# A change to a kernel

A Trainium2 kernel in Tile. Each change is traced through the code before it is run; then its result is given, and at the end why.

## The inputs

From the reference program:

~~~python
D_MODEL = 1024
BATCH = 1
SEQ = 256
DEPTH = 2
HEAD_DIM = 128
MOBA_HEADS = 4
RET_HEADS = 4
MOBA_BLOCK = 256
MOBA_TOPK = 3
MOBA_QCHUNK = 32
RET_CHUNK = 128
CONV_WIDTH = 3
PEER_HEADS = 8
PEER_NKEYS = 128
PEER_NEXPERTS = PEER_NKEYS * PEER_NKEYS
PEER_TOPK = 16
PEER_DKEY = 256
PEER_TOKCHUNK = 128
ROPE_THETA = 10000.0
EPS = 1e-6
N_EVEN = (DEPTH + 1) // 2
N_ODD = DEPTH // 2
MOBA_W = MOBA_HEADS * HEAD_DIM
RET_W = RET_HEADS * HEAD_DIM
EVEN_SPLITS = (MOBA_W, MOBA_W, MOBA_W, RET_W, RET_W, RET_W, RET_W)
EVEN_IN = sum(EVEN_SPLITS)
EVEN_OUT_IN = MOBA_W + RET_W
kernel_name = "moba_retention_shortconv_peer_hybrid"
_drawn_inputs = setup_inputs
def setup_inputs(seed: int = 0) -> dict:
    key = jax.random.key(seed)
    ks = jax.random.split(key, 16)
    f32 = jnp.float32
    nrm = lambda k, shape, sc: jax.random.normal(k, shape, f32) * sc
    return {
        "x": nrm(ks[0], (BATCH, SEQ, D_MODEL), 1.0),
        "norm_mix": 1.0 + nrm(ks[1], (DEPTH, D_MODEL), 0.02),
        "norm_ffn": 1.0 + nrm(ks[2], (DEPTH, D_MODEL), 0.02),
        "even_w_in": nrm(ks[3], (N_EVEN, D_MODEL, EVEN_IN), D_MODEL ** -0.5),
        "even_w_out": nrm(ks[4], (N_EVEN, EVEN_OUT_IN, D_MODEL), EVEN_OUT_IN ** -0.5),
        "odd_w_in": nrm(ks[5], (N_ODD, D_MODEL, 3 * D_MODEL), D_MODEL ** -0.5),
        "odd_conv": nrm(ks[6], (N_ODD, CONV_WIDTH, D_MODEL), CONV_WIDTH ** -0.5),
        "odd_w_out": nrm(ks[7], (N_ODD, D_MODEL, D_MODEL), D_MODEL ** -0.5),
        "peer_w_q": nrm(ks[8], (DEPTH, D_MODEL, PEER_HEADS * PEER_DKEY), D_MODEL ** -0.5),
        "peer_sub_keys": nrm(ks[9], (DEPTH, PEER_HEADS, 2, PEER_NKEYS, PEER_DKEY // 2), (PEER_DKEY // 2) ** -0.5),
        "peer_u": nrm(ks[10], (DEPTH, PEER_NEXPERTS, D_MODEL), D_MODEL ** -0.5),
        "peer_v": nrm(ks[11], (DEPTH, PEER_NEXPERTS, D_MODEL), 0.1),
        "final_norm": 1.0 + nrm(ks[12], (D_MODEL,), 0.02),
    }
def setup_inputs(seed=0):
    import zlib
    import numpy as np
    out = dict(_drawn_inputs(seed))
    spreads = {}
    factors = {'norm_ffn': 5.115, 'final_norm': 2.886}
    for name, (base, spread) in spreads.items():
        noise = np.random.default_rng([zlib.crc32(name.encode()), seed]).standard_normal(out[name].shape)
        drawn = base * np.exp(spread * noise) if base else spread * noise
        out[name] = __import__('jax').numpy.asarray(drawn.astype(out[name].dtype))
    for name, factor in factors.items():
        out[name] = (out[name] * factor).astype(out[name].dtype)
    return out
~~~

## The kernel

This version passes the check below. Parts that the changes do not touch are left out, as marked.

~~~python
from contextlib import ExitStack
import numpy as np
import concourse.bass as bass
import concourse.tile as tile
from concourse import mybir
from concourse._compat import with_exitstack
F32 = mybir.dt.float32
F32R = mybir.dt.float32r
BF16 = mybir.dt.bfloat16
F16 = mybir.dt.float16
U32 = mybir.dt.uint32
AF = mybir.ActivationFunctionType
OP = mybir.AluOpType
AX = mybir.AxisListType
PSUM = bass.MemoryType.PSUM
P = 128
S = 256
D = 1024
ND = D // P
# ... lines 20 to 24 left out
NK = 128
# ... lines 26 to 31 left out
TG = 96
TD = S - TG
STEPS = TG
SUB = 32
RAW = 8
ROWS = 2
MORE = 4
GT = 4
# ... lines 40 to 53 stand in the diff
C_ST = C_IO + P
# ... lines 55 to 61 stand in the diff
M_DEC = M_MASK + 3 * P
M_N = M_DEC + NH * 3 * P
def shape_constants():
    c = np.zeros((P, C_N), np.float32)
# ... lines 66 to 71 stand in the diff
    m = np.zeros((P, M_N), np.float32)
    half = HD // 2
    inv = (np.float32(10000.0) ** (-np.arange(half, dtype=np.float32) / np.float32(half))).astype(np.float32)
    ang = (np.arange(S, dtype=np.float32)[:, None] * inv[None, :]).astype(np.float32).astype(np.float64)
    cos = np.cos(ang)
    sin = np.sin(ang)
    cc = np.concatenate([cos, cos], axis=1).reshape(2, P, HD)
    ss = np.concatenate([-sin, sin], axis=1).reshape(2, P, HD)
    for th in range(2):
        m[:, M_COS + th * HD:M_COS + (th + 1) * HD] = cc[th]
        m[:, M_SIN + th * HD:M_SIN + (th + 1) * HD] = ss[th]
    idx = np.arange(P)
    diag = np.where(idx[None, :] <= idx[:, None], 0.0, -1.0e30)
    m[:, M_MASK:M_MASK + P] = diag
    m[:, M_MASK + 2 * P:M_MASK + 3 * P] = diag
    for h in range(NH):
        lg = np.log(1.0 - 2.0 ** (-5.0 - h))
        d0 = idx[None, :] - idx[:, None]
        dg = np.where(d0 >= 0, np.exp(lg * np.maximum(d0, 0)), 0.0) * SCALE
        off = np.exp(lg * (d0 + P)) * SCALE
# ... lines 92 to 96 left out
class Stream:
    SPLIT = 2
    def __init__(self, ctx, tc, srcs):
        self.nc = tc.nc
        self.srcs = srcs
        self.raw_pool = ctx.enter_context(tc.tile_pool(name="wraw", bufs=RAW))
        self.hi_pool = ctx.enter_context(tc.tile_pool(name="whi", bufs=3))
        self.lo_pool = ctx.enter_context(tc.tile_pool(name="wlo", bufs=3))
        self.more = None
        self.end = 0
        self.raw = {}
        self.part = {}
        self.nl = 0
        self.ns = 0
        self.nu = 0
    def _load(self):
        i = self.nl
        self.nl += 1
        t = self.raw_pool.tile([P, D], F32, tag="raw", name=f"raw{i}")
        src = self.srcs[i]
        (self.nc.scalar if len(src) > 2 and src[2] else self.nc.sync).dma_start(t, src[0])
        self.raw[i] = t
    def whole(self, i):
        return self.srcs[i][1] is None
    def _split(self):
        i = self.ns
        self.ns += 1
        if self.whole(i):
            return
        t = self.raw.pop(i)
        pools = self.more if i < self.end and (self.end - i) % 5 in self.deeper else (self.hi_pool, self.lo_pool)
        hi = pools[0].tile([P, D], F32R, tag="hi", name=f"hi{i}")
        lo = pools[1].tile([P, D], BF16, tag="lo", name=f"lo{i}")
        self.nc.scalar.copy(hi, t)
        eng = self.nc.gpsimd if self.srcs[i][1] else self.nc.vector
        eng.tensor_tensor(lo, t, hi.bitcast(F32), OP.subtract)
        self.part[i] = (hi, lo)
    def deep(self, pool, n, deeper):
        self.more = (pool, pool)
        self.deeper = deeper
        self.end = self.nu + n
    def depth(self):
        return self.SPLIT + (2 if self.ns < self.end else 0)
    def free(self, i):
        return i < 0 or (i < self.nu if self.whole(i) else i < self.ns)
    def ahead(self, extra=0):
        n = len(self.srcs)
        while True:
            if self.nl < n and self.free(self.nl - RAW):
                self._load()
            elif self.ns < min(n, self.nu + extra + self.depth()) and self.ns < self.nl:
# ... lines 148 to 150 left out
    def loads(self):
        while self.nl < len(self.srcs) and self.free(self.nl - RAW):
            self._load()
    def parts(self):
        self._split()
        self.loads()
    def next(self, ahead=True):
# ... lines 158 to 164 left out
        return self.part.pop(i)
@with_exitstack
def trunk_kernel(ctx, tc, x, small, cst, mcst, ew_in, ew_out, ow_in, ow_out, wq, keys, pu, pv, pun, gains, out):
# ... lines 168 to 170 left out
    gp = nc.gpsimd
    pe = nc.tensor
    pers = ctx.enter_context(tc.tile_pool(name="pers", bufs=1))
# ... lines 174 to 176 left out
    GORD = [0, 1, 3, 4, 2, 5, 6]
    srcs = []
    for g in GORD:
        srcs += [(ew_in[g * 4 + q], len(srcs) + q not in (0, 1, 2)) for q in range(4)]
    EC = [0, 1, 2, 3, 4, 5, 6, 7]
    srcs += [(ew_out[c], i % 2 == 0 and i < 6) for i, c in enumerate(EC)]
    def peer_srcs(l):
        r = [(wq[l, f], f not in (1, 2)) for f in range(NPAIR)]
        r += [(pu[l, i], None) for i in range(NK) if i not in PRE]
        r += [(pv[l, i], None, i % 2 == 1) for i in range(NK)]
# ... lines 187 to 189 left out
    srcs += [(ow_in[f], i > 1 and i % 2 == 1) for i, f in enumerate(OF)]
    srcs += [(ow_out[c], c % 2 == 0 and c < 6) for c in range(ND)]
    srcs += peer_srcs(1)
    h = pers.tile([P, 2, D], F32, tag="h", name="h")
    C = pers.tile([P, C_N], F32, tag="cst", name="cst")
    G = pers.tile([P, 8 * ND], F32, tag="small", name="small")
    ident = C[:, C_ID:C_ID + P]
    iota = C[:, C_IO:C_IO + P]
    Xb = pers.tile([P, ND, S], BF16, tag="xb", name="xb")
    XF = pers.tile([P, ND, TD], F32, tag="xf", name="xf")
# ... lines 200 to 202 left out
    st = Stream(ctx, tc, srcs)
# ... lines 204 to 213 left out
    def u_tile(A2, Ab, ps=None, ahead=True):
        hi, lo = st.next(ahead)
        if ps is None:
            ps = hid_tile(nm("hid"))
        def one(k, s_):
            pe.matmul(ps[:, :S], hi[:, k * P:(k + 1) * P], A2[:, k, s_, :], start=k == 0 and s_ == 0, stop=False)
# ... lines 220 to 225 left out
    def u_pair(A2, Ab, tail, pss=None):
        ws = [st.next(ahead=False) for _ in range(2)]
        pss = pss or [hid_tile(nm("hid")) for _ in range(2)]
        for k in range(ND):
            for s_ in range(2):
                for (hi, lo), ps in zip(ws, pss):
                    pe.matmul(ps[:, :S], hi[:, k * P:(k + 1) * P], A2[:, k, s_, :], start=k == 0 and s_ == 0,
                              stop=False)
            tail(k)
        for (hi, lo), ps in zip(ws, pss):
# ... lines 236 to 238 left out
    def v_mm(w, part, acc, th, col, first, last):
        hi, lo = w
        ah, al, ab = part
        t = slice(th * P, (th + 1) * P)
        c = slice(col * 512, (col + 1) * 512)
        return [
            lambda: pe.matmul(acc, ah[:, t], hi[:, c], start=first, stop=False),
            lambda: pe.matmul(acc, al[:, t], hi[:, c], start=False, stop=False),
            lambda: pe.matmul(acc, ab[:, t], lo[:, c], start=False, stop=last),
        ]
    def v_phase(n, part, each, norm):
        accs = [acc_tile(i, nm("acc")) for i in range(4)]
        for i in range(n - 2):
            each(i)
            w = st.next()
            p = part(i)
# ... lines 255 to 258 left out
        ws = [st.next(), st.next(ahead=False)]
        st.ahead(0)
        ps = [part(n - 2), part(n - 1)]
        for a in range(4):
            for j in range(2):
                run(v_mm(ws[j], ps[j], accs[a], a // 2, a % 2, False, j == 1))
                if a == 3 and j == 0:
                    norm.amid()
            v.tensor_tensor(h[:, a // 2, (a % 2) * 512:(a % 2 + 1) * 512], accs[a],
                            h[:, a // 2, (a % 2) * 512:(a % 2 + 1) * 512], OP.add)
            norm.done(a, accs[a])
    def rsqrt_of(pool, ssq, n, dim):
        ms = pool.tile([P, n], F32, tag="rs_ms", name=nm("ms"))
        y = pool.tile([P, n], F32, tag="rs_y", name=nm("y"))
        t = pool.tile([P, n], F32, tag="rs_t", name=nm("t"))
        v.tensor_scalar(ms, ssq, 1.0 / dim, EPS, op0=OP.mult, op1=OP.add)
        act.activation(t, ms, AF.Sqrt)
        v.reciprocal(y, t)
        v.tensor_tensor(t, y, y, OP.mult)
        v.tensor_tensor(t, t, ms, OP.mult)
# ... lines 279 to 285 stand in the diff
            pe.matmul(ps[:, :S], Z[:, :P], Z, start=True, stop=True)
    def new_x2():
        xv["x2"] = pers.tile([P, ND, 2, S], F32R, tag="x2", name=nm("x2"))
    class Sums:
        own = False
        def __init__(self):
            self.w = pers.tile([P, 2, 8], F32, tag="nw", name=nm("nw"))
        def table(self):
            act.activation(self.w[:, 0, 6:7], C[:, C_ONE:C_ONE + 1], AF.Sqrt)
        def square(self, a, junk):
            th, ch = a // 2, a % 2
            act.activation(junk, h[:, th, ch * 512:(ch + 1) * 512], AF.Square, accum_out=self.w[:, th, ch:ch + 1])
        def col(self, th, i):
            return self.w[:, th, i:i + 1]
        def scale(self, th):
            return self.col(th, 7)
        def mean0(self, th):
            v.tensor_scalar(self.col(th, 2), self.col(th, 0), 1.0 / D, EPS, op0=OP.mult, op1=OP.add)
        def root(self, th):
            act.activation(self.col(th, 3), self.col(th, 1), AF.Sqrt, scale=1.0 / D, bias=self.col(th, 2))
        def rstd(self, th):
            w = [self.col(th, i) for i in range(8)]
            v.scalar_tensor_tensor(w[5], w[1], 1.0 / D, w[2], op0=OP.mult, op1=OP.add)
            v.reciprocal(w[4], w[3])
            v.scalar_tensor_tensor(w[6], w[4], w[5], w[4], op0=OP.mult, op1=OP.mult)
            v.tensor_scalar(w[6], w[6], -0.5, 1.5, op0=OP.mult, op1=OP.add)
            v.tensor_tensor(w[7], w[4], w[6], OP.mult)
    class Norm(Sums):
        def __init__(self, gi):
            super().__init__()
            self.gi = gi
            self.ps = {}
        def warm(self):
            if self.gi in (1, 3):
                nc.sync.dma_start(XG[:, 1, :], gains[self.gi // 2])
            self.table()
        def turn(self, a):
            th, ch = a // 2, a % 2
            if th == 0:
                for j in range(2):
                    self.ps[ch, j] = acc_tile(j, nm("xt")) if ch else side_tile(nm("xt"))
            for k in range(4):
                kk = ch * 4 + k
                o = (k // 2 * 2 + th) * P
                pe.transpose(self.ps[ch, k % 2][:, o:o + P], h[:, th, kk * P:(kk + 1) * P], ident)
        def parts(self, ch, ks=range(4)):
            x2 = xv["x2"]
            for k in ks:
                kk = ch * 4 + k
                ps = self.ps[ch, k % 2][:, k // 2 * S:(k // 2 + 1) * S]
                gain = G[:, (3 + self.gi) * ND + kk:(3 + self.gi) * ND + kk + 1]
                act.activation(x2[:, kk, 0, :], ps, AF.Copy, scale=gain)
                v.scalar_tensor_tensor(x2[:, kk, 1, :], ps, gain, x2[:, kk, 0, :].bitcast(F32),
                                       op0=OP.mult, op1=OP.subtract)
                if k % 2:
                    gp.tensor_copy(Xb[:, kk - 1:kk + 1, :], x2[:, kk - 1:kk + 1, 0, :].bitcast(F32))
        def done(self, a, junk):
            if a == 1:
                self.turn(0)
            if a < 3:
                self.square(a, junk)
            if a == 1:
                self.mean0(0)
                self.root(0)
            if a == 2:
                self.turn(1)
                self.rstd(0)
                self.mean0(1)
                new_x2()
            if a == 3:
                self.parts(0, (2, 3))
                self.junk = junk
        def amid(self):
            self.turn(2)
            self.parts(0, (0, 1))
        def tail(self, k):
# ... lines 362 to 364 left out
            self.parts(1)
            self.square(3, self.junk)
            self.root(1)
            self.rstd(1)
            st.ahead(0)
        def first(self, junk):
# ... lines 371 to 373 left out
            self.parts(0, (0, 1))
            st._split()
            self.parts(0, (2, 3))
            st._split()
            self.parts(1)
            st._split()
            self.junk = junk
        def late(self, th):
            for a in (2 * th, 2 * th + 1):
                self.square(a, self.junk)
            self.mean0(th)
            self.root(th)
            self.rstd(th)
        def spread(self):
            ps = side_tile(nm("rb"))
            for th in range(2):
                pe.matmul(ps[:, th * P:(th + 1) * P], self.scale(th).to_broadcast([P, P]), ident, start=True, stop=True)
            return ps[:, :S]
        def rows(self):
            x2 = xv["x2"]
            def whole():
                v.tensor_tensor(XF, x2[:, :, 0, TG:].bitcast(F32), x2[:, :, 1, TG:].bitcast(F32), OP.add)
            def scaled():
                ps = self.spread()
                v.tensor_tensor(XF, XF, ps[:, None, TG:].to_broadcast([P, ND, TD]), OP.mult)
            def fetched():
                v.scalar_tensor_tensor(XG[:TG, 0, :], h[:TG, 0, :], self.scale(0)[:TG], XG[:TG, 1, :],
                                       op0=OP.mult, op1=OP.mult)
            def doubled():
                act.copy(XG[:TG, 1, :], XG[:TG, 0, :])
                for q in range(2):
                    gp.dma_start(XG[TG:, q, :], XG[q * SUB:(q + 1) * SUB, 0, :])
            return [fetched, doubled, whole, scaled]
    def back(fq, XT, th, ch):
        for b in range(4):
            pe.transpose(fq[:, b * P:(b + 1) * P], XT[:, ch * 4 + b, th * P:(th + 1) * P], ident)
    class Folded(Norm):
        def begin(self, XT, fold):
            st.parts()
            new_x2()
# ... lines 414 to 424 stand in the diff
        def ready(self, k):
            x2, XT = xv["x2"], self.XT
            gain = G[:, (3 + self.gi) * ND + k:(3 + self.gi) * ND + k + 1]
            act.activation(x2[:, k, 0, :], XT[:, k, :], AF.Copy, scale=gain)
            v.scalar_tensor_tensor(x2[:, k, 1, :], XT[:, k, :], gain, x2[:, k, 0, :].bitcast(F32),
                                   op0=OP.mult, op1=OP.subtract)
            if k % 2:
                gp.tensor_copy(Xb[:, k - 1:k + 1, :], x2[:, k - 1:k + 1, 0, :].bitcast(F32))
        def tail(self, k):
            if k == 1:
                st.parts()
            if k in (3, 7):
                ch = k // 4
                for th in range(2):
                    self.fq[th * 2 + ch] = hid_tile(nm("fq")) if ch else acc_tile(2 + th, nm("fq"))
                    back(self.fq[th * 2 + ch], self.XT, th, ch)
                junk = XF.rearrange("p k t -> p (k t)")[:, :512]
                for th in range(2):
                    act.activation(junk, self.fq[th * 2 + ch], AF.Square, accum_out=self.w[:, th, ch:ch + 1])
                    if ch == 0:
                        self.mean0(th)
                    else:
                        self.root(th)
                        self.rstd(th)
                if ch == 0:
                    self.settle(0, 2)
                else:
                    st.parts()
                    self.settle(1, 3)
                    st.parts()
        def settle(self, *quarters):
            for a in quarters:
# ... lines 457 to 504 stand in the diff
                for th in (1, 0):
                    self.fq[th, ch] = acc_tile(ch * 2 + 1 - th, nm("fq"))
            for th in (1, 0):
                pe.transpose(self.fq[th, ch][:, b % 4 * P:(b % 4 + 1) * P], self.GX[:, b, th * P:(th + 1) * P], ident)
        def sums(self, n):
            if n == 0:
                self.ssq = side_tile(nm("ssq"))
            for th in range(2):
                pe.matmul(self.ssq[:, th:th + 1], self.SQ[:, n, th * P:(th + 1) * P], C[:, C_ONE:C_ONE + 1],
                          start=n + th == 0, stop=n + th == 2, skip_group_check=True)
        def finish(self):
            self.sums(0)
            self.back(ND - 2)
            self.sums(1)
            self.back(ND - 1)
            ms, t, y, z = [self.w[:, :, i] for i in (2, 3, 4, 5)]
            v.tensor_scalar(ms, self.ssq[:, :2], 1.0 / D, EPS, op0=OP.mult, op1=OP.add)
            act.activation(t, ms, AF.Sqrt)
            v.reciprocal(y, t)
            v.tensor_tensor(t, y, y, OP.mult)
# ... lines 525 to 539 stand in the diff
    class Pump:
        def __init__(self):
            self.q = []
            self.credit = 0.0
        def add(self, *fs):
            self.q += [f if isinstance(f, tuple) else (1.0, f) for f in fs]
        def run(self, budget):
            self.credit = min(self.credit + budget, max(2 * budget, 3.0))
            while self.q and self.q[0][0] <= self.credit:
# ... lines 549 to 554 left out
        def flush(self):
            while self.q:
# ... lines 557 to 559 left out
    def split_act(c2, cb, k, src, t, alone=False):
        act.copy(c2[:, k, 0, t], src)
        if alone:
            act.copy(cb[:, k, t], src)
        v.tensor_tensor(c2[:, k, 1, t], src, c2[:, k, 0, t].bitcast(F32), OP.subtract)
        if not alone:
            gp.tensor_copy(cb[:, k, t], c2[:, k, 0, t].bitcast(F32))
    def new_ko(dtype=F32):
        n = NPAIR * NK * (2 if dtype is F16 else 1)
        xv["ko"] = pers.tile([P, n], dtype, tag="ko", name=nm("ko"))
        return xv["ko"]
    def load_keys(l):
        KO = new_ko()
        for c in (slice(0, 4 * NK), slice(4 * NK, NPAIR * NK)):
            gp.dma_start(KO[:, c], keys[l][:, c])
    def even_mixer(before, norm):
        with tc.tile_pool(name=nm("mix"), bufs=1) as mp, tc.tile_pool(name=nm("mix2"), bufs=2) as mp2:
            st.deep(mp2, 4 * len(GORD) + ND, (2, 3))
            M = mp.tile([P, M_N], F32, tag="mcst", name="mcst")
            nc.sync.dma_start(M[:, :M_MASK], mcst[:, :M_MASK])
            c2 = mp.tile([P, ND, 2, S], F32R, tag="c2", name="c2e")
            cb = mp.tile([P, ND, S], BF16, tag="cb", name="cbe")
            tr = {n: mp.tile([P, NH, S], F32, tag=f"tr{n}", name=f"tr{n}") for n in (0, 1, 3, 4)}
            nat = {n: mp.tile([P, 2, 512], F32, tag=f"nat{n}", name=f"nat{n}") for n in (2, 5, 6)}
            pT = {}
            def rope(g, gacc, th):
                def f():
                    accs = gacc[g]
                    t1 = mp2.tile([P, NH, HD], F32, tag="rt1", name=nm("rt1"))
                    t2 = mp2.tile([P, NH, HD], F32, tag="rt2", name=nm("rt2"))
# ... lines 590 to 593 left out
                    r = before.scale(th)
# ... lines 595 to 604 left out
            def rope_tr(g, th):
                def f():
                    src = roped.pop((g, th))
                    ps = side_tile(nm("rtr"))
                    for hh in range(NH):
                        pe.transpose(ps[:, hh * P:(hh + 1) * P], src[:, hh, :], ident)
                    act.copy(tr[g][:, :, th * P:(th + 1) * P], ps.rearrange("p (h t) -> p h t", h=NH))
                return f
            probs = {}
            def moba_scores(hh):
                def f():
# ... lines 616 to 619 left out
                    sb = mp2.tile([P, 3 * P], F32, tag="msb", name=nm("msb"), bufs=4)
                    w = mp2.tile([P, 8], F32, tag="mw", name=nm("mw"))
                    v.tensor_tensor(sb, ps[:, :3 * P], M[:, M_MASK:M_MASK + 3 * P], OP.add)
                    rg_ = [slice(0, P), slice(P, 3 * P)]
# ... lines 624 to 626 left out
                    for th in range(2):
                        act.activation(sb[:, rg_[th]], sb[:, rg_[th]], AF.Exp, bias=w[:, 2 + th:3 + th], scale=SCALE,
                                       accum_out=w[:, 4 + th:5 + th])
# ... lines 630 to 634 left out
            def moba_tr(hh):
                def f():
                    sb = probs.pop(hh)
                    ps = side_tile(nm("mt"))
                    for b in range(3):
                        pe.transpose(ps[:, b * P:(b + 1) * P], sb[:, b * P:(b + 1) * P], ident)
                    t = mp.tile([P, 3 * P], F32, tag=f"pT{hh}", name=nm("pT"))
                    act.copy(t, ps[:, :3 * P])
                    pT[hh] = t
                return f
            def moba_av(hh):
                def f():
                    t = pT[hh]
                    c = slice(hh * HD, (hh + 1) * HD)
# ... lines 649 to 667 left out
            def ret_av(hh):
                def f():
# ... lines 670 to 676 left out
                    for th in range(2):
                        j = mp2.tile([P, HD], F32, tag="rj", name=nm("rj"))
                        v.scalar_tensor_tensor(j, ro[:, th, c], 1.0, ro[:, th, c], op0=OP.mult, op1=OP.mult,
                                               accum_out=rss[:, th, hh:hh + 1])
# ... lines 681 to 695 left out
            def evac(g, gacc, fn):
                def f():
                    for th in range(2):
                        if th == 0 and g == 2:
                            v.tensor_scalar(nat[g][:, th, :], gacc[g][th], before.scale(th), None, op0=OP.mult)
                        else:
                            act.activation(nat[g][:, th, :], gacc[g][th], fn, scale=before.scale(th))
# ... lines 703 to 711 left out
            at(23, lambda: act.activation(rss[:, 0, 0:1], C[:, C_ONE:C_ONE + 1], AF.Silu))
            for i, *fs in (
# ... lines 714 to 727 left out
                    (19, rope_tr(4, 0), evac(2, gacc, AF.Copy)),
# ... lines 729 to 731 left out
                    (23, moba_av(3), ret_scores(2), evac(5, gacc, AF.Copy)),
# ... lines 733 to 737 left out
            for n, g in enumerate(GORD):
                gacc[g] = accs = [acc_tile((1 - n % 2) * 2 + th, nm("ea")) for th in range(2)]
                for q in range(4):
                    w = st.next()
                    todo = []
                    for d in range(2):
                        p = (xv["x2"][:, 2 * q + d, 0, :], xv["x2"][:, 2 * q + d, 1, :], Xb[:, 2 * q + d, :])
# ... lines 745 to 753 left out
            def each(i):
                if i == 2:
                    norm.warm()
                run(late.get(i, []))
            def part(i):
                c = EC[i]
                return c2[:, c, 0, :], c2[:, c, 1, :], cb[:, c, :]
            v_phase(ND, part, each, norm)
    def odd_mixer(before, norm):
# ... lines 763 to 769 stand in the diff
                w = [G[:, k * 3 + j:k * 3 + j + 1] for j in range(3)]
                if k == 0:
                    ps, pt = u_pair(xv["x2"], Xb, before.tail, [acc_tile(i, nm("hid")) for i in range(2)])
                    third = u_tile(xv["x2"], Xb, side_tile(nm("hid")), ahead=False)
                    rb = before.spread()
                    act.copy(rs[:, 0], rb)
# ... lines 776 to 780 left out
                else:
                    ps = u_tile(xv["x2"], Xb)
                u = us[k % 2]
                cg = mp2.tile([P, S], F32, tag="cg", name=nm("cg"))
                v.tensor_tensor(cg, ps[:, :S], rs[:, 1], OP.mult)
                ps = u_tile(xv["x2"], Xb) if k else pt
                v.tensor_tensor(u[:, 2:], ps[:, :S], cg, OP.mult)
                if k == 0:
                    st.parts()
                y = mp2.tile([P, S], F32, tag="y", name=nm("y"))
# ... lines 791 to 793 left out
                if k == 0:
                    st.parts()
                ps = u_tile(xv["x2"], Xb, acc_tile(1, nm("hid")) if k == 1 else None) if k else third
# ... lines 797 to 799 left out
                split_act(c2, cb, k, z, slice(0, S))
            def each(i):
                if i == 2:
                    norm.warm()
            v_phase(ND, lambda c: (c2[:, c, 0, :], c2[:, c, 1, :], cb[:, c, :]), each, norm)
    class Gather:
        TOTAL = 2 * STEPS
        def __init__(self, pool):
            few = pool.tile([P, ROWS, D], F32, tag="grow", name=nm("grow"))
            self.rows = [few[:, i, :] for i in range(ROWS)]
            self.acc = [pool.tile([P, D], F32, tag=f"gacc{q}", name=nm("gacc")) for q in range(3)]
            self.hid = pool.tile([P, STEPS], F32, tag="ghid", name=nm("ghid"))
            self.known = 0
            self.rate = 0.0
            self.i = 0
            self.c = 0
            self.credit = 0.0
            self.later = {}
        def widen(self):
            t = pers.tile([P, MORE, D], F32, tag="x2", name=nm("rows"))
            self.rows += [t[:, i, :] for i in range(MORE)]
        def row(self, s_):
            return self.rows[s_] if s_ < ROWS else self.rows[s_ % (ROWS + MORE)]
        def issue(self):
            while (self.i < self.TOTAL and (self.i < self.known or self.known == STEPS)
                   and self.i < self.c + len(self.rows)):
                s_ = self.i
                self.i += 1
                table = pun if s_ < STEPS else pv.rearrange("l i p d -> (l i p) d")
                gp.indirect_dma_start(self.row(s_), None, table,
                                      bass.IndirectOffsetOnAxis(IG[:, 0, s_ % STEPS:s_ % STEPS + 1].bitcast(U32), 0))
        def consume(self):
            s_ = self.c
            r = self.row(s_)
            j = s_ % STEPS
            q = j // SUB
            w = self.hid[:, j:j + 1]
            if s_ < STEPS:
                v.scalar_tensor_tensor(r, r, 1.0, XG[:, q % 2, :], op0=OP.mult, op1=OP.mult, accum_out=w)
                if s_ == SUB - 1:
                    gp.dma_start(XG[TG:, 0, :], XG[2 * SUB:TG, 0, :])
                if j % SUB == SUB - 1:
                    w = self.hid[:, q * SUB:(q + 1) * SUB]
# ... lines 843 to 864 stand in the diff
                self.credit -= 1.0
                self.consume()
                self.issue()
            self.credit = min(self.credit, 3.0)
    def peer(l, before, norm):
        with tc.tile_pool(name=nm("hg"), bufs=1) as hp:
            HG = hp.tile([P, NK, TD], F32, tag="hg", name=nm("hg"))
            flat = HG.rearrange("p i t -> p (i t)")
            off = [SCR]
            def scr(n):
                o = off[0]
                off[0] += n
                assert off[0] <= NK * TD
# ... lines 878 to 880 left out
            hk = NPAIR // 2 * NK
            SC = [[None, scr(hk)] for _ in range(2)]
            first_late = off[0] // TD
            for s_ in SC:
                s_[0] = scr(hk)
            m1, m2 = SC[0][0], SC[1][0]
            def sc(th, f):
                o = f % PH * NK
                return SC[th][f // PH][:, o:o + NK]
# ... lines 890 to 902 left out
            ga = Gather(hp)
# ... lines 904 to 907 left out
            one = p2.tile([P, D // 2], F32, tag="one", name=nm("one"), bufs=1)
            def fetch(i):
                k = PRE[i]
                if k < 11:
                    t = [flat[:, k * D:(k + 1) * D]]
                elif k < 14:
                    t = [ga.acc[k - 11]]
                elif 14 < k < 18:
                    t = [st.hi_pool.tile([P, D], F32R, tag="hi", name=nm("uhi")).bitcast(F32)]
                elif k > 19:
# ... lines 918 to 920 left out
                elif k == 18:
                    t = [Xb.rearrange("p k s -> p (k s)").bitcast(F32)]
                else:
                    n = 1 if k == 14 else 2
                    t = [st.lo_pool.tile([P, D], BF16, tag="lo", name=nm("ulo")).bitcast(F32) for _ in range(n)]
                    t += [one] * (2 - n)
                n = D // len(t)
                for j, p in enumerate(t):
# ... lines 929 to 947 left out
                ps = side_tile(nm("sc"))
# ... lines 949 to 1066 left out
            for f in range(NPAIR):
# ... lines 1068 to 1071 left out
                if f == 1:
                    rows = before.rows()
# ... lines 1074 to 1150 left out
            def dense_u(i):
                if i in PRE:
                    w = there.pop(i)
                else:
                    t = st.next()
                    w = [t[:, k * P:(k + 1) * P] for k in range(ND)]
                ps = acc_tile(i % 4, nm("hid")) if i % 4 < 2 else hid_tile(nm("hid"))
                for k in range(ND):
                    pe.matmul(ps[:, :TD], w[k], XF[:, k, :], start=k == 0, stop=k == ND - 1)
# ... lines 1160 to 1163 left out
            def weight_parts(j, low=True):
                raw = st.raw[first + j]
                whi[j] = st.hi_pool.tile([P, D], F32R, tag="hi", name=nm("vhi"))
                act.copy(whi[j], raw)
                if low:
                    weight_rest(j)
            def weight_rest(j):
                raw = st.raw[first + j]
                wlo[j] = st.lo_pool.tile([P, D], BF16, tag="lo", name=nm("vlo"))
                v.tensor_tensor(wlo[j], raw, whi[j].bitcast(F32), OP.subtract)
            first = st.nu + NK - len(PRE)
            for i in range(NK):
# ... lines 1176 to 1178 left out
                elif early_u:
                    fetch(early_u.pop(0))
                if i == NK - 1:
                    gst["rate"] = 1.0
                    while gst["g"] < NG:
# ... lines 1184 to 1191 left out
                if gst["g"] < 0:
# ... lines 1193 to 1196 left out
                    else:
                        gst["g"] = 0
                        gst["rate"] = NG / (2.0 * (NK - 10 - i))
# ... lines 1200 to 1206 left out
                ga.rate = (0.9 if 8 <= i < 46 else 0.6) if gst["g"] < 0 else (UPTO[l] - ga.c) / (NK - CALM - i) if i < NK - CALM else 0.6
                if i < NK - QUIET:
                    ga.step()
                elif i in (NK - QUIET, NK - QUIET + 2):
                    weight_parts(i - NK + QUIET + 1)
            upool.close()
            vpool = ExitStack()
            vp = vpool.enter_context(tc.tile_pool(name=nm("vp"), bufs=2))
# ... lines 1215 to 1221 stand in the diff
            def run_of(j):
                n = 1
                while j + n in SPL:
                    n += 1
                return n
            def row_parts(j):
# ... lines 1228 to 1230 left out
                act.copy(hs[:, :, 0, :], HG[:, j:j + n, :])
                act.copy(hb, HG[:, j:j + n, :])
# ... lines 1233 to 1241 left out
            def products(b, i, w):
                m = dict(start=i == 0, skip_group_check=True)
                c = slice(b * P, (b + 1) * P)
                if i not in SPL:
                    pe.matmul(vo[b][:, TG:S], w[:, c], HG[:, i, :], stop=i == NK - 1, **m)
                    return
                hi, lo, (hs, hb) = whi[i], wlo[i], hsb[i]
                pe.matmul(vo[b][:, TG:S + TD], hi[:, c], hs, stop=False, **m)
                pe.matmul(vo[b][:, TG:S], lo[:, c], hb, stop=i == NK - 1, **m)
            def carry(i):
                j = i + AHEAD
                if 4 <= j and j in SPL:
                    weight_parts(j, False)
                    if j - 1 not in SPL:
                        row_parts(j)
                if 4 <= j - 1 and j - 1 in SPL:
# ... lines 1258 to 1263 stand in the diff
                    norm.warm()
                m = dict(start=False, stop=False, skip_group_check=True)
# ... lines 1266 to 1272 stand in the diff
                    for b in range(ND):
                        products(b, i, w)
                else:
                    hi, lo, (hs, hb) = whi[i], wlo[i], hsb[i]
                    m = dict(start=i == 0, stop=False, skip_group_check=True)
                    for b in range(ND):
                        pe.matmul(vo[b][:, TG:S + TD], hi[:, b * P:(b + 1) * P], hs, **m)
                    for b in range(ND):
                        pe.matmul(vo[b][:, TG:S], lo[:, b * P:(b + 1) * P], hb, **m)
# ... lines 1282 to 1297 stand in the diff
            ws = [st.next(ahead=False) for _ in range(END)]
            st.loads()
# ... lines 1300 to 1308 stand in the diff
                pend.clear()
                norm.block(b, pend)
            run(pend)
            if last:
                norm.finish()
            vpool.close()
    with tc.manual_schedule():
        norms = [Norm(0)]
        nc.sync.dma_start(G, small)
        nc.sync.dma_start(C[:, :P], cst[:, :P])
        for th in range(2):
            (nc.scalar if th else nc.sync).dma_start(h[:, th, :], x[th])
        nc.sync.dma_start(C[:, P:], cst[:, P:])
        v.memset(Z, 0.0)
        act.activation(norms[0].w[:, 0, 6:7], Z[:, 0:1], AF.Sqrt)
        for _ in range(3):
            st._load()
        busy(24)
        norms[0].first(hid_tile(nm("junk")))
        a = Norm(1)
        even_mixer(norms[0], a)
        b = Folded(2)
# ... lines 1331 to 1337 stand in the diff
    a = {n: np.asarray(t) for n, t in inputs.items()}
    def ct(t):
        return np.ascontiguousarray(t)
    c, m = shape_constants()
    gains = np.stack([a["norm_mix"][0], a["norm_ffn"][0], a["norm_mix"][1], a["norm_ffn"][1], a["final_norm"]])
    conv = a["odd_conv"][0].reshape(3, ND, P).transpose(2, 1, 0).reshape(P, 3 * ND)
    small = np.concatenate([conv] + [gains[i].reshape(ND, P).T for i in range(5)], axis=1)
    arrays = {
        "x": ct(a["x"].reshape(2, P, D)),
        "small": ct(small),
        "cst": c,
        "mcst": m,
        "ew_in": ct(a["even_w_in"][0].reshape(4, 2, P, 7, 512).transpose(3, 0, 2, 1, 4)).reshape(28, P, D),
        "ew_out": ct(a["even_w_out"][0].reshape(ND, P, D)),
        "ow_in": ct(a["odd_w_in"][0].reshape(ND, P, 3 * ND, P).transpose(2, 1, 0, 3)).reshape(3 * ND, P, D),
        "ow_out": ct(a["odd_w_out"][0].reshape(ND, P, D)),
        "wq": ct(a["peer_w_q"].reshape(2, ND, P, NPAIR, P).transpose(0, 3, 2, 1, 4)).reshape(2, NPAIR, P, D),
        "keys": ct(a["peer_sub_keys"].reshape(2, NPAIR, NK, P).transpose(0, 3, 1, 2)).reshape(2, P, NPAIR * NK),
# ... lines 1356 to 1362 stand in the diff
    o = nc.dram_tensor("out", (2, P, D), F32, kind="ExternalOutput").ap()
    with tile.TileContext(nc) as tc:
        trunk_kernel(tc, *args, o)
    r = run_bass_kernel_spmd(nc, [arrays], core_ids=[0])
    return r.results[0]["out"].reshape(1, S, D)
~~~

## The check

Each version is built for the chip and then run in the instruction-level simulator with its race detector on. The run must end, and the outputs must be finite and agree with the reference within bounds. A version can fail by a data race, a semaphore race, a deadlock, NaN or inf, wrong values, a read of memory that it has not written, or a refusal by the build. The simulator fills memory that was never written with NaN and refuses most reads of bytes that still belong to an earlier tile. Tile gives a tile its slot at its first write; tiles of one tag take their slots in the order in which the code first writes them, while other ready work may be reordered; a deadlock over slots is found when the kernel is built.

## Change 1, to the kernel above

~~~diff
--- before.py
+++ after.py
@@ -40,14 +40,14 @@
 UNIT = 2.0 ** 15
 SCR = 11 * D
 UPTO = (112, 110)
-SPL = [i for i in range(NK) if i % 2 or i % 4 == 0 and i > 0]
+END = 3
+SPL = [i for i in range(NK - END) if i % 2 or i % 4 == 0 and i > 0]
 CODE = 64.0
 WHOLE = 1.5 * 2.0 ** 23
 PRE = {5 * k: k for k in range(11)} | {23: 20, 43: 21, 58: 14, 64: 15, 70: 11, 76: 16, 82: 18, 88: 12, 94: 17, 100: 13, 106: 19}
 AHEAD = 3
 QUIET = 4
 CALM = 11
-END = 3
 NG = TD // GT
 C_ID = 0
 C_IO = C_ID + P
@@ -55,7 +55,8 @@
 C_DS = C_ST + TK
 C_IB = C_DS + TK
 C_ONE = C_IB + TK
-C_N = C_ONE + 1
+C_M = C_ONE + 1
+C_N = C_M + 3 * TG
 M_COS = 0
 M_SIN = M_COS + 2 * HD
 M_MASK = M_SIN + 2 * HD
@@ -66,6 +67,11 @@
     c[:, C_ID:C_ID + P] = np.eye(P)
     c[:, C_IO:C_IO + P] = np.arange(P)[None, :]
     c[:, C_ONE] = 1.0
+    for q in range(3):
+        for t in range(TG):
+            c[t, C_M + q * TG + t] = 1.0
+            if t // SUB == q:
+                c[TG + t % SUB, C_M + q * TG + t] = 1.0
     c[:, C_ST:C_ST + TK] = np.array(STARTS)[None, :]
     c[:, C_DS:C_DS + TK] = np.diff(np.array([0] + STARTS))[None, :]
     c[:, C_IB:C_IB + TK] = np.arange(TK)[None, :]
@@ -279,7 +285,7 @@
         v.tensor_scalar(t, t, -0.5, 1.5, op0=OP.mult, op1=OP.add)
         v.tensor_tensor(y, y, t, OP.mult)
         return y
-    Z = pers.tile([P, S], BF16, tag="z", name="z")
+    Z = Xb[:, 0, :]
     def busy(n):
         ps = hid_tile(nm("busy"))
         for _ in range(n):
@@ -414,11 +420,12 @@
             self.XT = XT
             self.fq = {}
             self.fold = fold
+            st.parts()
         def block(self, b, pend):
             self.fold(b)
             if b:
                 self.ready(b - 1)
-            if b == 3:
+            if b == 5:
                 st.parts()
             if b == ND - 1:
                 self.ready(b)
@@ -457,48 +464,29 @@
                 act.copy(h[:, a // 2, a % 2 * 512:(a % 2 + 1) * 512], self.fq[a])
     class Final(Sums):
         own = True
-        def __init__(self, g):
-            super().__init__()
-            self.g = g
-            self.junk = Xb.rearrange("p k t -> p (k t)")[:, :512]
         def warm(self):
-            nc.sync.dma_start(self.g, gains[2])
             self.table()
-        def fetched(self):
-            rows = slice(0, TG)
-            for ch in range(2):
-                act.activation(self.junk, h[:, 0, ch * 512:(ch + 1) * 512], AF.Square,
-                               accum_out=self.w[:, 0, ch:ch + 1])
-            self.mean0(0)
-            self.root(0)
-            self.rstd(0)
-            v.scalar_tensor_tensor(h[rows, 0, :], h[rows, 0, :], self.scale(0)[rows], self.g[rows],
-                                   op0=OP.mult, op1=OP.mult)
-            nc.sync.dma_start(out[0, rows, :], h[rows, 0, :])
         def begin(self, XT, fold):
             t = pers.tile([P, ND * 2 * S], F32, tag="x2", name=nm("fin"))
             self.GX = t[:, :ND * S].rearrange("p (b t) -> p b t", b=ND)
-            self.put = t[:, ND * S:ND * S + 2 * D // 2].rearrange("p (c d) -> p c d", c=2)
+            self.put = t[:, ND * S:ND * S + D].rearrange("p (c d) -> p c d", c=2)
             self.SQ = t[:, ND * S + D:ND * S + D + 2 * S].rearrange("p (n t) -> p n t", n=2)
-            self.rows = t[:, ND * S + D + 2 * S:ND * S + D + 2 * S + 2 * 256].rearrange("p (c d) -> p c d", c=2)
             self.XT = XT
             self.fold = fold
             self.fq = {}
-            v.memset(self.GX[:, :, :TG], 0.0)
-            v.memset(self.SQ, 1.0)
         def block(self, b, pend):
             self.fold(b)
             self.ready(b)
             if b > 1:
                 pend.append(lambda: self.back(b - 2))
         def ready(self, b):
-            xt = self.XT[:, b, TG:]
+            xt = self.XT[:, b, :]
             gain = G[:, 7 * ND + b:7 * ND + b + 1]
-            sq = self.SQ[:, 1 if b else 0, TG:]
+            sq = self.SQ[:, 1 if b else 0, :]
             act.activation(sq, xt, AF.Square)
-            v.tensor_scalar(self.GX[:, b, TG:], xt, gain, None, op0=OP.mult)
+            v.tensor_scalar(self.GX[:, b, :], xt, gain, None, op0=OP.mult)
             if 0 < b < ND - 1:
-                v.tensor_tensor(self.SQ[:, 0, TG:], self.SQ[:, 0, TG:], sq, OP.add)
+                v.tensor_tensor(self.SQ[:, 0, :], self.SQ[:, 0, :], sq, OP.add)
         def back(self, b):
             ch = b // 4
             if b % 4 == 0:
@@ -525,15 +513,14 @@
             v.tensor_tensor(t, t, ms, OP.mult)
             v.tensor_scalar(t, t, -0.5, 1.5, op0=OP.mult, op1=OP.add)
             v.tensor_tensor(z, y, t, OP.mult)
-            sc = [self.w[:, th, 5:6] for th in range(2)]
-            some = slice(TG, P)
-            act.activation(self.put[:, 0], self.fq[1, 0], AF.Copy, scale=sc[1])
-            nc.scalar.dma_start(out[1, :, :512], self.put[:, 0])
-            v.tensor_scalar(self.put[:, 1], self.fq[1, 1], sc[1], None, op0=OP.mult)
-            nc.sync.dma_start(out[1, :, 512:], self.put[:, 1])
-            act.activation(h[some, 0, :512], self.fq[0, 0][some], AF.Copy, scale=sc[0][some])
-            v.tensor_scalar(h[some, 0, 512:], self.fq[0, 1][some], sc[0][some], None, op0=OP.mult)
-            nc.sync.dma_start(out[0, some, :], h[some, 0, :])
+            for n, (th, ch) in enumerate(((1, 0), (1, 1), (0, 0), (0, 1))):
+                o = self.put[:, ch] if th else h[:, 0, ch * 512:(ch + 1) * 512]
+                sc = self.w[:, th, 5:6]
+                if n % 2:
+                    v.tensor_scalar(o, self.fq[th, ch], sc, None, op0=OP.mult)
+                else:
+                    act.activation(o, self.fq[th, ch], AF.Copy, scale=sc)
+                nc.sync.dma_start(out[th, :, ch * 512:(ch + 1) * 512], o)
     def run(fs):
         for f in fs:
             f()
@@ -763,7 +750,7 @@
         with tc.tile_pool(name=nm("mix"), bufs=1) as mp, tc.tile_pool(name=nm("mix2"), bufs=2) as mp2:
             c2 = mp.tile([P, ND, 2, S], F32R, tag="c2", name="c2o")
             cb = mp.tile([P, ND, S], BF16, tag="cb", name="cbo")
-            st.deep(mp2, 4 * ND, (1, 2))
+            st.deep(mp2, 4 * ND, (3, 4))
             rs = mp.tile([P, 2, S], F32, tag="rs", name="rs")
             us = []
             for k in range(ND):
@@ -843,22 +830,12 @@
                     g = IG[:, 1, q * SUB:(q + 1) * SUB]
                     self.later[s_ + 2] = lambda: act.activation(w, w, AF.Gelu)
                     self.later[s_ + 4] = lambda: v.tensor_tensor(w, w, g, OP.mult)
-            elif j == 0:
-                v.tensor_scalar(self.acc[0], r, w, None, op0=OP.mult)
             elif j % SUB == 0:
-                v.scalar_tensor_tensor(self.acc[q][:TG], r[:TG], w[:TG], self.acc[q - 1][:TG], op0=OP.mult, op1=OP.add)
-                v.tensor_scalar(self.acc[q][TG:], r[TG:], w[TG:], None, op0=OP.mult)
-                self.part(q - 1)
+                v.tensor_scalar(self.acc[q], r, w, None, op0=OP.mult)
             else:
                 v.scalar_tensor_tensor(self.acc[q], r, w, self.acc[q], op0=OP.mult, op1=OP.add)
-            if s_ == self.TOTAL - 1:
-                self.part(2)
             self.later.pop(s_, lambda: None)()
             self.c += 1
-        def fold(self, a):
-            v.tensor_tensor(h[:TG, 0, :], self.acc[a][:TG], h[:TG, 0, :], OP.add)
-        def part(self, q):
-            gp.dma_start(self.acc[0][q * SUB:(q + 1) * SUB, :], self.acc[q][TG:, :])
         def step(self):
             self.credit += self.rate
             while self.credit >= 1.0 and self.c < self.i:
@@ -1215,7 +1192,7 @@
             XT = XG.rearrange("p q d -> p (q d)")[:, :ND * S].rearrange("p (b t) -> p b t", b=ND)
             assert ga.c >= STEPS
             last = norm.own
-            ga.rate = (ga.TOTAL - ga.c) / (NK - 8.5)
+            ga.rate = (ga.TOTAL - ga.c) / (NK - 6.5)
             vo = [acc_tile(b, nm("vo")) for b in range(4)]
             vo += [side_tile(nm("vo")) for _ in range(2)] + [hid_tile(nm("vo")) for _ in range(2)]
             halves = new_ko(F32R).rearrange("p (a n) -> p a n", a=2)[:, :, :6 * TD]
@@ -1258,6 +1235,10 @@
                     weight_rest(j - 1)
                     if "rest" in hsb:
                         row_rest()
+            def leave(b, q):
+                pe.matmul(vo[b][:, :TG], ga.acc[q][:, b * P:(b + 1) * P], C[:, C_M + q * TG:C_M + (q + 1) * TG],
+                          start=False, stop=False, skip_group_check=True)
+            sent = 0
             for i in range(NK - END):
                 carry(i)
                 if i == NK - 10:
@@ -1266,7 +1247,7 @@
                 if 16 <= i < 16 + ND:
                     b = i - 16
                     c = slice(b * P, (b + 1) * P)
-                    pe.matmul(vo[b][:, TG:P], h[:, 0, c], ident[:, TG:], **m)
+                    pe.matmul(vo[b][:, :P], h[:, 0, c], ident, **m)
                     pe.matmul(vo[b][:, P:S], h[:, 1, c], ident, **m)
                 w = st.next()
                 if i not in SPL:
@@ -1282,16 +1263,13 @@
                     whi.pop(i), wlo.pop(i), hsb.pop(i)
                 if i > 1:
                     ga.step()
-                if i == NK - 6:
-                    assert ga.c == ga.TOTAL
-                    ga.fold(2)
-                if i == NK - 5:
-                    ga.fold(0)
-                if i == NK - 4 and last:
-                    norm.fetched()
+                while sent < 2 and ga.c > STEPS + (sent + 1) * SUB + 1:
+                    for b in range(ND):
+                        leave(b, sent)
+                    sent += 1
+            assert ga.c == ga.TOTAL and sent == 2
             def fold(b):
-                t = slice(TG if last else 0, S)
-                act.copy(XT[:, b, t], vo[b][:, t])
+                act.copy(XT[:, b, :], vo[b][:, :S])
                 v.tensor_tensor(XT[:, b, TG:], vo[b][:, S:S + TD], XT[:, b, TG:], OP.add)
             for i in range(NK - END, NK):
                 carry(i)
@@ -1300,9 +1278,7 @@
             norm.begin(XT, fold)
             pend = []
             for b in range(ND):
-                if not last:
-                    pe.matmul(vo[b][:, :TG], h[:, 0, b * P:(b + 1) * P], ident[:, :TG], start=False, stop=False,
-                              skip_group_check=True)
+                leave(b, 2)
                 for n, w in enumerate(ws):
                     products(b, NK - END + n, w)
                 run(pend)
@@ -1331,7 +1307,7 @@
         peer(0, a, b)
         a = Norm(3)
         odd_mixer(b, a)
-        peer(1, a, Final(XF.rearrange("p k t -> p (k t)")[:, :D]))
+        peer(1, a, Final())
 def kernel(**inputs):
     import concourse.bacc as bacc
     from concourse.bass_utils import run_bass_kernel_spmd
@@ -1356,7 +1332,7 @@
         "pu": ct(a["peer_u"].reshape(2, NK, P, ND, P).transpose(0, 1, 4, 3, 2)).reshape(2, NK, P, D),
         "pv": ct(a["peer_v"].reshape(2, NK, P, D)),
         "pun": ct(a["peer_u"].reshape(2 * NK * P, D)),
-        "gains": ct(np.broadcast_to(gains[[1, 3, 4], None, :], (3, P, D))),
+        "gains": ct(np.broadcast_to(gains[[1, 3], None, :], (2, P, D))),
     }
     nc = bacc.Bacc("TRN2", target_bir_lowering=False, num_devices=1)
     args = [nc.dram_tensor(n, t.shape, mybir.dt.from_np(t.dtype), kind="ExternalInput").ap() for n, t in arrays.items()]
~~~

### Trace

**Step 1. Hunks in order.**
- Constants: `END` moves up; `SPL` stops at row 124; `C` gains 288 columns at `C_M`.
- `shape_constants`: three 128x96 fold matrices.
- `Z` becomes `Xb[:, 0, :]`.
- `Folded.begin` gains a second `st.parts()`; in `block`, `b == 3` becomes `b == 5`.
- `Final`: fetched rows go; all 256 tokens pass through `GX`, `SQ` and `fq`; four output DMAs.
- Odd mixer: `st.deep(..., (3, 4))`, touching tags `hi` and `lo`.
- `Gather`: the three `acc` tiles become independent; `fold` and `part` go.
- `peer`: new rate, `leave` matmuls into `vo[b][:, :TG]`, h transposed whole at rows 16 to 23, full-width `fold`.
- `Final()` takes no argument; `gains` has two rows.

**Step 2. Constants.** `C[:, P:]` is loaded by `nc.sync.dma_start(C[:, P:], cst[:, P:])`, which covers `C_M` to `C_N`. Matrix q maps partition t to token t for t < 96, and partition 96 + t%32 to token t when t // 32 == q. `C` grows by 1152 bytes and `z` gives back 512. The SBUF total cannot be formed.

**Step 3. `Z`.** `Xb` precedes it and `v.memset(Z, 0.0)` writes it before `busy(24)`. `Norm.parts` overwrites it afterwards through the tracked tile. Any other call of `busy` is left out of the print.

**Step 4. Gather sums.** At s=96, 128 and 160, `v.tensor_scalar(self.acc[q], r, w, ...)` writes all 128 partitions of acc 0, 1 and 2. The other steps add in place. Each acc leaves once, so nothing is counted twice. `leave` for q=0 needs c > 129, while acc[0] is complete at c = 128; for q=1 it needs c > 161 against 160. The q=2 matmul follows the assertion `ga.c == ga.TOTAL`.

Does that assertion hold? Steps run for i = 2..124, 123 of them. With rem rows left the rate is rem/121.5, so 122 steps give at least rem credits. The credit cap of 3 does not bite at a rate near 0.63, and `issue` runs after every consume. It holds.

**Step 5. PSUM bits in `vo`.** Row 0 is not in `SPL`, so its matmul with `start` writes columns 96:256. The Trainium skill's PSUM page says such a matmul clears the bits of the whole bank in the quadrants written. The h matmul at row 16+b then overwrites columns 0:96 and adds in 96:128. `leave` comes later than row 0 and carries no start, so it adds, or overwrites where it comes first. Operands are fp32 from SBUF on both sides, output 96 columns: legal.

**Step 6. Rows near the end.** `run_of(123)` is 2: rows 123 and 124. `carry(121)` splits 124, and `carry(122)` writes its low part. Rows 125 to 127 use `w` with `HG` directly. Parts of `row_parts` are left out, so n = 2 there is unseen, though it needs fewer columns than a run of three.

**Step 7. `Final`.** `put` is t[2048:3072] as two halves of 512 and `SQ` is t[3072:3584], inside 4096. `GX` and `SQ` are written in full before the transposes and sums. `back(0)` runs at b=3 on banks of acc 0 and 1, already folded; `back(4)` at b=7 takes 2 and 3. Four stores cover `out`. `gains[gi // 2]` asks for 0 and 1. This closes.

**Step 8. Splits entering the odd mixer.** Count r = end - i, with 32 tiles. `Folded.begin` splits r=32 and 31, and b=5 splits r=30. `st.deep` has not run, so all are in `hi_pool` (3 slots); the `whi` tiles are spent by row 124. In `tail`, r=29 (29%5=4) and r=28 (3) go deep, and r=27 (2) takes r=32's slot. Its hi copy waits for matmuls already issued. Its lo waits for r=32's lo matmuls, which come later on TensorE but need only `Xb`. No cycle there. In the middle, tile i+5 takes the slot of i and at most five are live.

**Step 9. Splits leaving the odd mixer.** At the end of `v_phase` come `ws = [st.next(), st.next(ahead=False)]` and `st.ahead(0)`. The two are r=2 and r=1. Under `(3, 4)` both are shallow (2%5=2, 1%5=1). The first `st.next()` has already split wq 0; then nu = end and `depth()` is 2, so `ahead(0)` splits up to end+2: wq 1. Both are shallow because i >= end.

The shallow order is r=5, r=2, r=1, wq0, wq1 over three `hi` slots. wq0 takes r=5's slot. wq1 must take that of r=2, which is `ws[0]`. Four live tiles meet three slots. Under the former `(1, 2)` both `ws` tiles were in `mp2`; in the even mixer's `(2, 3)` only r=1 is shallow, and three tiles fit.

**Step 10. Is waiting harmless?** `self.nc.scalar.copy(hi, t)` for wq1 is placed before any matmul of the closing loop. r=2's hi is last read at a=3, j=0. Between them:
- `norm.done(0, accs[0])` issues `square(0, junk)` on ScalarE, which writes accs[0] as junk, behind the copy.
- `norm.done(2)` calls `turn(1)`: th=0, ch=1, so `acc_tile(j, ...)` with j=0 and 1 takes the banks of accs[0] and accs[1] again, and TensorE writes them.

So `turn(1)` waits for `square(0)`, which sits behind the wq1 copy. That copy waits for the a=3 matmuls, which sit behind `turn(1)` on TensorE. The skill's PSUM page calls ScalarE's queue strict FIFO, and TensorE runs its matmuls in program order. In code order this is a closed circle over a slot.

Could the square be placed before the copy? Other ready work may be reordered, which would break the circle. The body is under `tc.manual_schedule()`, whose name points to code order, but its body is not printed. The wait for r=2's slot itself is certain.

**Step 11. Weighing.** The arithmetic of the new fold, the row timing and the final norm close. The one place that does not close is the phase change `(3, 4)`, where wq1's hi copy needs the slot of a tile whose last matmuls come after work waiting on the same ScalarE queue. The forecast is a deadlock over slots found at the build; a pass remains possible if the scheduler moves `square(0)` ahead of the copy.

Verdict before the run: it deadlocks (chance of passing: 36 in 100).

### Result

The version deadlocked.

~~~text
DeadlockException: Deadlock detected!
Tile hi319_9139 (needed by I-9141, InstTensorCopy from kernel.py::136) is waiting for a slot of tag 'hi' of pool 'whi' (bufs=3); all of that tag's slots are held by hi316_9073, hi317_9091, hi318_9133.
Tile raw327_9143 (needed by I-9144, InstDMACopy from kernel.py::123) is waiting for a slot of tag 'raw' of pool 'wraw' (bufs=8); all of that tag's slots are held by raw319_8929, raw320_8962, raw321_8998, raw322_9039, raw323_9057, raw324_9077, raw325_9095, raw326_9137.
If the tiles on a line above must be live at the same time, raise bufs= for their tag or give some of them another tag.
  line 1340, in kernel: with tile.TileContext(nc) as tc:
~~~

## Trying a fix

Steps 9 and 10 found it: `hi316` and `hi317` are r=2 and r=1, `hi318` is wq0, and waiting `hi319` is wq1; `raw327` follows it. One of the two closing tiles must go deep while r=29 stays deep: residues 2 and 4.

~~~diff
--- before.py
+++ after.py
@@ -751,5 +751,5 @@
             c2 = mp.tile([P, ND, 2, S], F32R, tag="c2", name="c2o")
             cb = mp.tile([P, ND, S], BF16, tag="cb", name="cbo")
-            st.deep(mp2, 4 * ND, (3, 4))
+            st.deep(mp2, 4 * ND, (2, 4))
             rs = mp.tile([P, 2, S], F32, tag="rs", name="rs")
             us = []
~~~

At the end the shallow order becomes r=5, r=3, r=1, wq0, wq1, so wq1 takes the slot of r=3, whose matmuls precede the closing loop. On entry r=29 and r=27 are deep, and r=28 takes the slot of r=32 at k=7. Its low part now waits on VectorE for later TensorE matmuls that need only `Xb`. Pool sizes are unchanged. The second `peer` and `Final` are still unproved by the build. Chance of passing: 80 in 100.

The patched version passed the check.

The run confirms that `(2, 4)` removes the deadlock and that the second `peer` and `Final` pass the check; the patched version was not run on a chip. The patch cures the fault and gives up only the pair `(3, 4)`: every tile whose r leaves 3 on division by 5 turns shallow, and every tile that leaves 2 goes deep, except r=32, which is split before `st.deep` runs. "must go deep" is too strong, since a fourth slot for both `hi` and `lo` could also serve if space allows. A fourth `hi` slot alone would leave the `lo` subtract of wq1 waiting for the `lo` slot of r=2, with the adds into `h` behind it on VectorE. No run shows that r=29 has to stay deep. "whose matmuls precede the closing loop" rests on left-out lines 255 to 258.

## Why change 1 failed

The deciding rule, from the message and the code: a slot is free only after its tile's last reader, so under `tc.manual_schedule()`, where each engine keeps the code order, a prefetch must not need the slot of a tile whose last matmuls wait for work queued behind that prefetch. In the kernel before the change, `(1, 2)` kept both `ws` tiles in `mp2`, and the query weights took slots whose readers came earlier.

On a chip. The build stops while the instructions are being ordered, so no program exists and nothing reaches a chip.

The trace in hindsight. The forecast before the run was right, and step 9 decided it.

Step 10 is false where it says that placing the square before the copy "would break the circle", and step 11 repeats it with "a pass remains possible if the scheduler moves `square(0)`". That square reads the quarter of `h` written by the add on `accs[0]`. The add follows on VectorE the `lo` subtract of wq1, whose flag is False and which needs wq1's `hi`. Moving the square alone is therefore no way out.

The result settles the doubt over reordering: the build found no order. Step 10 rested on the unprinted body of `tc.manual_schedule()`, step 6 on unseen parts of `row_parts`. The patched version's pass supports the count of live tiles in step 9.

To carry over. When a change alters which weight tiles go to a second pool, list the last tiles of the phase with the prefetches split before their final matmuls, and compare the tiles live per tag with `bufs`. Follow the waiting split's copy and subtract to the work queued behind them on both engines.
